# A change to a kernel

A Trainium2 kernel in raw Bass. Each change is traced through the code before it is run; then its result is given, and at the end why.

## The inputs

From the reference program:

~~~python
D_MODEL = 1024
BATCH = 1
SEQ = 256
DEPTH = 1
D_MIX = D_MODEL
RWKV_WIDTH = D_MIX // 2
RWKV_HEAD_DIM = 64
RWKV_HEADS = RWKV_WIDTH // RWKV_HEAD_DIM
DECAY_LORA = 64
ICLR_LORA = 64
GATE_LORA = 128
GLA_V_WIDTH = D_MIX - RWKV_WIDTH
GLA_HEADS = 4
GLA_DV = GLA_V_WIDTH // GLA_HEADS
GLA_DK = GLA_DV // 2
GLA_K_WIDTH = GLA_HEADS * GLA_DK
GLA_GATE_LORA = 16
GLA_TAU = 16.0
GLA_CHUNK = 16
N_GROUPS = 4
EXPERTS_PER_GROUP = 8
N_EXPERTS = N_GROUPS * EXPERTS_PER_GROUP
TOP_K = 2
D_EXPERT = 512
MOE_BLOCK = 128
RMS_EPS = 1e-6
RWKV_GN_EPS = 64e-5
RWKV_SPLITS = (RWKV_WIDTH, RWKV_WIDTH, RWKV_WIDTH, DECAY_LORA, DECAY_LORA, ICLR_LORA, ICLR_LORA, GATE_LORA)
GLA_SPLITS = (GLA_K_WIDTH, GLA_K_WIDTH, GLA_V_WIDTH, GLA_GATE_LORA, GLA_GATE_LORA, GLA_V_WIDTH)
RWKV_COLS = sum(RWKV_SPLITS)
D_IN_PROJ = RWKV_COLS + sum(GLA_SPLITS)
DEPTH_2 = 2
N_EVEN = (DEPTH_2 + 1) // 2
N_ODD = DEPTH_2 // 2
Q_BLOCK = 128
EPS = 1e-6
SB_HEADS = 8
SB_HEAD_DIM = 64
MLA_HEADS = 8
def setup_inputs(seed=0):
    out = dict(first_inputs(seed))
    for name, value in second_inputs(seed + 1).items():
        if name != "x":
            out[name + "_2"] = value
    return out
def setup_inputs(seed=0):
    import zlib
    import numpy as np
    out = dict(_drawn_inputs(seed))
    spreads = {}
    factors = {'rw_ln_b': 4.122,
     'moe_b_coarse': 3.5,
     'moe_b_fine': 3.016,
     'att_q_latent_norm_2': 5.425,
     'att_kv_latent_norm_2': 3.754,
     'att_q_norm_2': 3.385,
     'att_k_norm_2': 4.162,
     'ssm_norm_2': 42.958,
     'ssm_a_re_2': 200.0,
     'dffn_norm_2': 5.68,
     'moe_norm_2': 4.348,
     'ssm_a_im_2': 2.9,
     'ssm_log_dt_2': 2.913,
     'ssm_b_re_2': 2.863,
     'ssm_b_im_2': 3.255,
     'ssm_c_re_2': 2.995,
     'ssm_c_im_2': 2.827}
    for name, (base, spread) in spreads.items():
        noise = np.random.default_rng([zlib.crc32(name.encode()), seed]).standard_normal(out[name].shape)
        drawn = base * np.exp(spread * noise) if base else spread * noise
        out[name] = jnp.asarray(drawn.astype(out[name].dtype))
    for name, factor in factors.items():
        out[name] = (out[name] * factor).astype(out[name].dtype)
    return out
~~~

## The kernel

This version passes the check below. Parts that the changes do not touch are left out, as marked.

~~~python
from contextlib import ExitStack
import numpy as np
import concourse.bass as bass
from concourse import mybir
F32 = mybir.dt.float32
ALU = mybir.AluOpType
ACT = mybir.ActivationFunctionType
AXX = mybir.AxisListType.X
P = 128
T = 256
TT = T // P
D = 1024
KT = D // P
CH = 64
NCH = T // CH
# ... lines 16 to 20 left out
W = NH * HD
# ... lines 22 to 33 left out
N_E1, F1 = 32, 512
# ... lines 35 to 40 stand in the diff
                  ("ln2", 8), ("att", 8), ("qlat", 2), ("kvlat", 1), ("dffn", 8), ("ssm", 8), ("moe", 8),
# ... lines 42 to 44 left out
NPAR = _n
# ... lines 46 to 52 left out
def constants():
# ... lines 54 to 56 left out
    up = same & (r < c)
# ... lines 58 to 65 left out
    k["levf"] = np.concatenate(lev, 1)
    k["levb"] = np.concatenate([m.T for m in lev], 1)
# ... lines 68 to 73 stand in the diff
    k["eye2"] = (r % HD) == i[None, :HD]
    k["causal"] = np.where(c <= r, 0.0, -1e30)
# ... lines 76 to 88 left out
class Ring:
    def __init__(self, banks, filled, emptied, stages):
        self.banks, self.filled, self.emptied = banks, filled, emptied
        self.at, n = {}, 0
        for name, count in stages:
            self.at[name] = n
            n += count
        self.total = n
    def bank(self, n):
        return self.banks[n % 4]
    def claim(self, pe, n):
        if n >= 4:
            pe.wait_ge(self.emptied, n - 3)
        return self.banks[n % 4]
    def take(self, eng, n):
        eng.wait_ge(self.filled, n + 1)
        return self.banks[n % 4]
    def landed(self, eng, n):
        eng.wait_ge(self.emptied, n + 1)
class Own:
    def __init__(self, eng, sem):
        self.eng, self.sem, self.n = eng, sem, 0
    def __call__(self, ins):
        ins.then_inc(self.sem, 1)
        self.n += 1
        return self.n
    def settle(self):
        if self.n:
            self.eng.wait_ge(self.sem, self.n)
def block_kernel(nc, a, out):
    ctx = ExitStack()
    with ctx:
        def sb(name, shape, dt=F32, stack=None):
            return (stack or ctx).enter_context(nc.sbuf_tensor(name, shape, dt))
        def sem(name):
            return ctx.enter_context(nc.semaphore(name))
        par = sb("par", [P, NPAR])
        rows = sb("rows", [P, NROW])
        con = sb("con", [P, NCONST])
        x_sb = sb("x_sb", [P, TT, D])
        xn = sb("xn", [P, TT, D])
        hT = sb("hT", [P, KT, T])
        st = sb("st", [P, 96])
        slot = [sb(f"slot{i}", [P, KT, FC]) for i in range(3)]
        def pcol(name, i=0, n=1):
            o = PAR[name][0] + i
            return par[:, o:o + n]
# ... lines 136 to 138 left out
        def cst(name, i=0, n=None):
            o, m = C0[name]
            n = m if n is None else n
            return con[:, o + i * n:o + i * n + n]
        ident = cst("ident")
        psum = [ctx.enter_context(nc.psum_tensor(f"ps{i}", [P, 512], F32)) for i in range(8)]
# ... lines 145 to 170 left out
        a2 = sb("a2", [P, W], stack=rw)
# ... lines 172 to 188 left out
        X = sca[:, 0, :].rearrange("p (h c) -> p h c", h=NH)
# ... lines 190 to 195 left out
        S = sb("S", [P, NCH, 4, HD], stack=rw)
# ... lines 197 to 201 left out
        lat = sb("lat", [P, TT, 416], stack=att)
# ... lines 203 to 232 left out
        ffn = ExitStack()
        sg = sb("sg", [P, 2, T], stack=ffn)
        hact = sb("hact", [P, 2, 4, T], stack=ffn)
        wr = sb("wr", [P, KT, 48], stack=ffn)
        lg = sb("lg", [P, TT, 36], stack=ffn)
# ... lines 238 to 243 stand in the diff
        lora_in = sem("lora_in")
# ... lines 245 to 247 left out
        slot_in = [sem(f"slot_in{i}") for i in range(6)]
        v_filled, v_emptied = sem("v_filled"), sem("v_emptied")
        s_filled, s_emptied = sem("s_filled"), sem("s_emptied")
# ... lines 251 to 276 left out
        p_ready = sem("p_ready")
# ... lines 278 to 283 stand in the diff
        s5_h = sem("s5_h")
# ... lines 285 to 290 left out
        V = Ring(psum[0:4], v_filled, v_emptied, [
            ("ln1", 4), ("gl_z", 2)]
# ... lines 293 to 310 stand in the diff
            loads[name] = (i, uses[i])
# ... lines 312 to 314 left out
        moe1_use = list(uses)
# ... lines 316 to 321 left out
                use(f"f{u}_{j}", 3 * (u % 2) + j)
# ... lines 323 to 328 stand in the diff
            return slot[i]
        win = a["w_in"][0].rearrange("(t p) n -> p t n", p=P)
        ROOTS = ["ln1", "gla", "kk", "gn", "ln2", "lnf", "att", "lat", "heads", "dffn", "ssm", "moe"]
        NORMS = ["ln1", "ln2", "att", "dffn", "ssm", "moe"]
        block = ctx.enter_context(nc.Block())
# ... lines 334 to 341 stand in the diff
            sp.dma_start(par[:], a["par"]).then_inc(misc_in, 16)
            sp.dma_start(con[:], a["con"]).then_inc(misc_in, 16)
# ... lines 344 to 346 left out
            sp.dma_start(rows[:], a["rows"].partition_broadcast(P)).then_inc(misc_in, 16)
            sp.dma_start(gw2[:], a["gw2"]).then_inc(misc_in, 16)
# ... lines 349 to 352 left out
            sp.wait_ge(mixed, 1)
            sp.dma_start(w2[:], a["w2"]).then_inc(lora_in, 16)
            sp.dma_start(a2[:], a["a2"]).then_inc(lora_in, 16)
            sp.dma_start(g2[:], a["rw_g2"][0]).then_inc(lora_in, 16)
            load("r3", win[:, :, 1536:RW_COLS], V, V.at["rw_p"] + 1)
            wo = a["w_out"][0].rearrange("(t p) n -> p t n", p=P)
            load("o0", wo[:, :, 0:512], V, V.at["rw_p"] + 3)
            load("o1", wo[:, :, 512:1024], V, V.at["rw_p"] + 5)
# ... lines 361 to 375 stand in the diff
            unit(0, g1[0], u1[0], d1[0], None, None)
            unit(1, g1[1], u1[1], d1[1], None, None)
            with sp.Fori(1, N_E1 // 2) as i:
                for s in range(2):
                    e = 2 * i + s
# ... lines 381 to 424 stand in the diff
                    n = 2 * i + s
                    e, c = n // NFC, (n % NFC) * FC
# ... lines 427 to 433 stand in the diff
        @block.tensor
        def _(pe):
            def mm(o, l, r, start=True, stop=True):
                return nc.tensor.matmul(o, l, r, start=start, stop=stop)
# ... lines 438 to 446 left out
            def project_T(o, w, c, width=P):
                for k in range(KT):
                    last = mm(o, w[:, k, c:c + width], hT[:, k, :], k == 0, k == KT - 1)
                return last
# ... lines 451 to 468 left out
            project_T(S_.claim(pe, S_.at["gl_g"])[0:32, 0:T], w, 0, 32).then_inc(S_.filled, 1)
# ... lines 470 to 478 left out
            for d in range(DIRS):
# ... lines 480 to 507 left out
                for e in range(2):
                    b = V.claim(pe, V.at[f"gl{d}_y"] + e)
                    o = 64 * e
                    for t in range(TT):
                        for k in range(2):
                            h, q = 2 * k + e, (2 * t + k) * P
                            for c in range(2):
                                g = 2 * t + c
                                first = g == order[0]
# ... lines 517 to 693 left out
            def out_proj(names, n):
                for c, name in enumerate(names):
                    w = arrived(pe, name)
# ... lines 697 to 728 stand in the diff
            pe.wait_ge(router_in, 16)
            b = V.claim(pe, V.at["route1"])
# ... lines 731 to 737 stand in the diff
            for i in range(2):
# ... lines 739 to 745 left out
            for t in range(TT):
                project(S_.claim(pe, S_.at["sv"] + t)[:, :], w, t, 0, 512).then_inc(S_.filled, 1)
            w = arrived(pe, "a3")
            for t in range(TT):
                project(S_.claim(pe, S_.at["lat"] + t)[:, 0:416], w, t, 0, 416).then_inc(S_.filled, 1)
# ... lines 751 to 780 left out
            for h in range(NH):
# ... lines 782 to 790 left out
                mm(b[:, T:2 * T], cst("after"), lf[:, 1, :]).then_inc(V.filled, 1)
# ... lines 792 to 801 left out
            for h in range(NH):
# ... lines 803 to 813 left out
                nc.tensor.transpose(b[:, 2 * P:3 * P], za[:, 0, T + P:2 * T], ident).then_inc(S_.filled, 1)
# ... lines 815 to 827 left out
            turn(V.at["dffn"])
# ... lines 829 to 835 stand in the diff
            w = arrived(pe, "s0")
# ... lines 837 to 860 left out
            for t in range(TT):
                for c in range(2):
                    for r, ring in ((1, S_), (0, V)):
# ... lines 864 to 867 left out
                        last.then_inc(ring.filled, 1)
# ... lines 869 to 872 left out
            b = V.claim(pe, V.at["route2"])
# ... lines 874 to 880 stand in the diff
            def f(o, i, func, bias=0.0, scale=1.0, **k):
                return nc.scalar.activation(o, i, func, bias=bias, scale=scale, **k)
            def root(name, o, i):
                act.wait_ge(meansq, ROOTS.index(name) + 1)
# ... lines 885 to 898 left out
            for t in range(TT):
                b = S_.take(act, S_.at["gl_og"] + t)
                f(ogs[:, t, :], b[:, :], ACT.Silu).then_inc(S_.emptied, 1)
# ... lines 902 to 926 left out
            for d in range(DIRS):
# ... lines 928 to 944 left out
                for t in range(TT):
# ... lines 946 to 953 left out
# ... lines 954 to 973 stand in the diff
                empty(S_.at["sqk"] + j, (sqkT[:, 2 * j:2 * j + 2, :].rearrange("p a b -> p (a b)"), whole,
# ... lines 975 to 996 left out
            for h in range(NH):
# ... lines 998 to 1004 left out
                if h % 2:
# ... lines 1006 to 1012 stand in the diff
# ... lines 1013 to 1025 left out
            root("moe", st[:, 4:6], st[:, 2:4])
            act.wait_ge(logit_max, 2)
# ... lines 1028 to 1035 stand in the diff
            vec = nc.vector
            def tt(o, x, y, op):
                return vec.tensor_tensor(o, x, y, op)
            def ts(o, x, s1, op0, s2=None, op1=None):
                return vec.tensor_scalar(o, x, s1, s2, op0, op1) if op1 is not None else \
                    vec.tensor_scalar(o, x, s1, None, op0)
            def stt_(o, x, s, y, op0, op1):
                return vec.scalar_tensor_tensor(out=o, in0=x, scalar=s, in1=y, op0=op0, op1=op1)
            def do(ins):
                own(ins)
                own.settle()
            def signal(ins, s, value):
                ins.then_inc(s, 1)
                dve.wait_ge(s, value)
# ... lines 1050 to 1055 left out
            def rooted_(name):
                dve.wait_ge(rooted, ROOTS.index(name) + 1)
            def mean_square(name, i, o, n, eps):
                signal(ts(o, i, 1.0 / n, ALU.mult, eps, ALU.add), meansq, ROOTS.index(name) + 1)
            def norm(name, dst=None):
# ... lines 1061 to 1068 left out
                for t in range(TT):
                    ins = ts((dst or xn)[:, t, :], x_sb[:, t, :], st[:, 6 + t:7 + t], ALU.mult)
                    if t == 0 or dst is not None:
                        own(ins)
                if dst is None:
                    ins.then_inc(normed, 1)
# ... lines 1075 to 1360 left out
            do(ts(st[:, 18:20], st[:, 18:20], 1.0, ALU.add))
            do(tt(st[:, 18:20], st[:, 18:20], st[:, 12:14], ALU.mult))
# ... lines 1363 to 1387 stand in the diff
            turned(V.at["att"], "att")
            S_.landed(dve, S_.at["lat"] + 1)
# ... lines 1390 to 1404 left out
            for k in range(3):
                j = V.at["lat"] + k // 2
                b = V.take(dve, j)
                ins = ts(latT[:, k, :], b[:, (k % 2) * T:(k % 2) * T + T],
                         pcol("qlat", k) if k < 2 else pcol("kvlat"), ALU.mult)
                if k:
                    ins.then_inc(V.emptied, 1)
# ... lines 1412 to 1485 left out
            for h in range(NH):
# ... lines 1487 to 1491 left out
                tt(za[:, 1, T + P:2 * T], b[:, T + P:2 * T], cst("causal"), ALU.add).then_inc(V.emptied, 1)
# ... lines 1493 to 1501 left out
                signal(ts(za[:, 0, T:2 * T], za[:, 0, T:2 * T], st[:, 29:30], ALU.mult), p_ready, h + 1)
            add_out(V.at["wout2"])
# ... lines 1504 to 1511 stand in the diff
# ... lines 1512 to 1586 left out
            for j in range(16):
# ... lines 1588 to 1591 left out
                v0, v1 = vst[:, 0, :], vst[:, 1, :]
# ... lines 1593 to 1631 left out
            vec.tensor_copy(lm[:, :, 0:8], b[:, 0:16].rearrange("p (t c) -> p t c", t=TT)).then_inc(V.emptied, 1)
# ... lines 1633 to 1638 left out
            do(ts(st[:, 18:20], st[:, 18:20], 1.0, ALU.add))
# ... lines 1640 to 1652 stand in the diff
        "ssm_w_glu_2", "moe_router_2", "moe_w_gate_2", "moe_w_up_2", "moe_w_down_2"]
def layout(x):
    col = lambda v: v.reshape(-1, P).T
    f = np.float32
    par = [x["ln1_w"], x["rw_mu"], x["rw_w0_f"], x["rw_w0_b"], x["rw_a0_f"], x["rw_a0_b"], x["rw_k_k"],
# ... lines 1658 to 1667 left out
    for r, (b, c) in enumerate((("ssm_b_re_2", "ssm_c_re_2"), ("ssm_b_im_2", "ssm_c_im_2"))):
        bb = x[b][0].reshape(4, 4, 2, 64, 16)
        cc = x[c][0].reshape(16, 2, 16, 64)
# ... lines 1671 to 1698 left out
~~~

## The check

Each version is built for the chip and then run in the instruction-level simulator with its race detector on. The run must end, and the outputs must be finite and agree with the reference within bounds. A version can fail by a data race, a semaphore race, a deadlock, NaN or inf, wrong values, a read of memory that it has not written, or a refusal by the build. The simulator fills memory that was never written with NaN and refuses most reads of bytes that still belong to an earlier tile. The race detector takes semaphore waits and drains, with what follows from them, as order. Queue order serves between TensorE's matmuls and transposes, except in the row-tile case below; on another engine it does not order a compute instruction's write after an earlier compute instruction's read, whatever the distance. It also counts as data races, when nothing orders them, two engines on one PSUM bank and 32-partition quadrant, reads included; two matmuls from different row tiles of one tiling mode into one bank and quadrant; and two Pool instructions in which different Q7 cores both read or both write the same 16 partitions, the cores being counted from each operand's start partition. A wait on an engine's compute instruction covers its earlier compute instructions. Most reads of SBUF or PSUM bytes last written under another tensor's name are refused, padding included.

## Change 1, to the kernel above

~~~diff
--- before.py
+++ after.py
@@ -35,6 +35,7 @@
 N_E2, F2 = 8, 3584
 FC = 512
 NFC = F2 // FC
+CAP = P
 PAR = {}
 _n = 0
 for _name, _c in (("ln1", 8), ("mu", 15), ("w0", 8), ("a0", 8), ("k_k", 4), ("k_a", 4), ("r_k", 4), ("gb", 4),
@@ -68,6 +69,7 @@
     k["headones"] = (r // HD) == (c // HD)
     t = np.arange(T)
     k["reset"] = np.concatenate([np.tile(t % CH != 0, (P, 1)), np.tile(t % CH != CH - 1, (P, 1))], 1)
+    k["iota"] = np.tile(np.arange(CAP), (P, 1))
     k["before"] = r < c
     k["after"] = r > c
     k["ones"] = np.ones((P, P))
@@ -238,6 +240,17 @@
         lm = sb("lm", [P, TT, 32], stack=ffn)
         top = sb("top", [P, TT, 8], stack=ffn)
         wexp = sb("wexp", [P, TT, N_E1], stack=ffn)
+        msk = sb("msk", [P, TT, N_E1], stack=ffn)
+        rank = sb("rank", [P, TT, N_E1], stack=ffn)
+        cnt = sb("cnt", [P, 2], stack=ffn)
+        over = sb("over", [P, 1], mybir.dt.int32, stack=ffn)
+        sel = sb("sel", [P, 2, TT, CAP], stack=ffn)
+        selT = sb("selT", [CAP, T], stack=ffn)
+        xgT = sb("xgT", [P, 2, KT, CAP], stack=ffn)
+        sgx = sb("sgx", [CAP, FC], stack=ffn)
+        hsb = sb("hsb", [CAP, FC], stack=ffn)
+        hTs = sb("hTs", [P, 4, CAP], stack=ffn)
+        yacc = sb("yacc", [CAP, D], stack=ffn)
         ffn.close()
         misc_in = sem("misc_in")
         x_in = sem("x_in")
@@ -278,6 +291,10 @@
         logit_max = sem("logit_max")
         logit_exp = sem("logit_exp")
         silu_done = sem("silu_done")
+        ranked = sem("ranked")
+        route_known = sem("route_known")
+        gu_read = sem("gu_read")
+        down_read = sem("down_read")
         s5_arg = sem("s5_arg")
         s5_val = sem("s5_val")
         s5_mat = sem("s5_mat")
@@ -293,18 +310,53 @@
             + [(f"gl{d}_{n}", c) for d in range(DIRS) for n, c in (("q", 2), ("h", 2), ("y", 2))]
             + [("rw_p", 8), ("kk", 2)]
             + [(f"rw{d}_{n}", c) for d in range(DIRS) for n, c in (("t0", inv_items), ("t1", inv_items), ("s", 2), ("y", 2))]
-            + [("bonus", 1), ("gate", 2), ("mixT", 4), ("wout", 4), ("ln2", 4), ("route1", 1), ("moe1", 4 * N_E1),
+            + [("bonus", 1), ("gate", 2), ("mixT", 4), ("wout", 4), ("ln2", 4), ("route1", 1), ("rank1", 1),
                ("att", 4), ("lat", 2), ("q_up", 4), ("kv_up", 4), ("stick", 16), ("mla", 8), ("wout2", 4),
                ("dffn", 4), ("ffn", 4 * NFC), ("ssm", 4), ("u", 2), ("s5", 32), ("glu", 4),
-               ("moe", 4), ("route2", 1), ("moe2", 4 * N_E2 * NFC)])
+               ("moe", 4), ("route2", 1), ("rank2", 1)])
         S_ = Ring(psum[4:8], s_filled, s_emptied, [
             ("gl_qk", 2), ("gl_v", 2), ("gl_g", 1), ("gl_og", 2), ("gl0_kt", 1), ("gl1_kt", 1),
             ("vt", 2)]
             + [(f"rw{d}_{n}", c) for d in range(DIRS) for n, c in (("lora", 4), ("t0", 8), ("t1", 8))]
-            + [("moe1", 4 * N_E1), ("sqk", 4), ("sv", 2), ("lat", 2), ("headsT", 8)]
+            + [("sqk", 4), ("sv", 2), ("lat", 2), ("headsT", 8)]
             + [(f"st{h}", 1) for h in range(HP)]
             + [(f"ml{h}", c) for h in range(HP) for c in (3,)]
-            + [("ffn", 4 * NFC), ("glu", 4), ("moe2", 4 * N_E2 * NFC)])
+            + [("ffn", 4 * NFC), ("glu", 4)])
+        class Experts:
+            def __init__(self, name, count, nfc, done, used, last_s):
+                self.name, self.count, self.nfc, self.done, self.used, self.last_s = \
+                    name, count, nfc, done, used, last_s
+                self.hid_filled, self.hid_emptied = sem(name + "_hid_filled"), sem(name + "_hid_emptied")
+                self.out_filled, self.out_emptied = sem(name + "_out_filled"), sem(name + "_out_emptied")
+                self.dense_silu = sem(name + "_dense_silu")
+                self.x_filled, self.x_emptied = sem(name + "_x_filled"), sem(name + "_x_emptied")
+                self.y_filled, self.y_emptied = sem(name + "_y_filled"), sem(name + "_y_emptied")
+                self.z_filled, self.z_emptied = sem(name + "_z_filled"), sem(name + "_z_emptied")
+                self.silu, self.sel_ready = sem(name + "_silu"), sem(name + "_sel_ready")
+                full = self.items(False, False)
+                self.len = len(full)
+                self.first_len = self.len - 1
+                self.back = {n: i - self.len for i, n in enumerate(full)}
+            def items(self, first, last):
+                out = []
+                for c in range(self.nfc):
+                    out += [f"gate{c}"] + [f"hT{c}"] * (not (first and c == 0)) + [f"up{c}"]
+                    if c == self.nfc - 1 and not last:
+                        out += ["ga", "gb"]
+                    if c == min(1, self.nfc - 1):
+                        out += ["selT"]
+                return out
+            def walk(self, eng, expert):
+                expert(0, 0, 2, True, False)
+                base = 2 + self.first_len
+                with eng.Fori(0, self.count // 2 - 1) as i:
+                    expert(i, 1, base + 2 * self.len * i, False, False)
+                    expert(i, 2, base + 2 * self.len * i + self.len, False, False)
+                i = self.count // 2 - 1
+                expert(i, 1, base + 2 * self.len * i, False, True)
+                return base + 2 * self.len * i + self.len - 2
+            def phase(self, k, first):
+                return 2 if first else (2 + self.first_len + (self.len if k == 2 else 0)) % 4
         loads, uses = {}, [0] * 6
         def use(name, i):
             uses[i] += 1
@@ -323,6 +375,15 @@
         for n, i in (("s0", 3), ("s1", 4), ("s2", 5)):
             use(n, i)
         moe2_use = list(uses)
+        moe1 = Experts("moe1", N_E1, 1, 0, moe1_use, S_.at["rw1_t1"] + 7)
+        moe2 = Experts("moe2", N_E2, NFC, N_E1 + NFC, moe2_use, S_.at["glu"] + 3)
+        def either(eng, x, dense, gathered):
+            eng.wait_ge(route_known, 1 if x is moe1 else 2)
+            flag = eng.value_load(over[0:1, 0:1], min_val=0, max_val=1)
+            with eng.If(flag > 0):
+                dense(x)
+            with eng.Else():
+                gathered(x)
         def arrived(eng, name):
             i, n = loads[name]
             eng.wait_ge(slot_in[i], 16 * n)
@@ -334,8 +395,10 @@
         @block.sync
         def _(sp):
             def load(name, src, ring=None, item=None):
-                if ring is not None:
+                if isinstance(ring, Ring):
                     sp.wait_ge(ring.filled, item + 1)
+                elif ring is not None:
+                    sp.wait_ge(ring, item)
                 i, n = loads[name]
                 sp.dma_start(slot[i][:, 0:src.shape[1], 0:src.shape[2]], src).then_inc(slot_in[i], 16)
             sp.dma_start(x_sb[:], a["x"][0].rearrange("(t p) d -> p t d", p=P)).then_inc(x_in, 16)
@@ -361,15 +424,14 @@
             def unit(parity, gate, up, down, vwait, swait):
                 s = 3 * parity
                 if vwait is not None:
-                    sp.wait_ge(v_filled, vwait)
+                    sp.wait_ge(gu_read, vwait)
                 sp.dma_start(slot[s][:], gate.rearrange("(t p) n -> p t n", p=P)).then_inc(slot_in[s], 16)
                 sp.dma_start(slot[s + 1][:], up.rearrange("(t p) n -> p t n", p=P)).then_inc(slot_in[s + 1], 16)
                 if swait is not None:
-                    sp.wait_ge(s_filled, swait)
+                    sp.wait_ge(down_read, swait)
                 sp.dma_start(slot[s + 2][:].rearrange("p a b -> p (a b)").rearrange("p (t n) -> p t n", t=4),
                              down.rearrange("(t p) n -> p t n", p=P)).then_inc(slot_in[s + 2], 16)
             g1, u1, d1 = a["moe_w_gate"][0], a["moe_w_up"][0], a["moe_w_down"][0]
-            v1, s1 = V.at["moe1"], S_.at["moe1"]
             sp.wait_ge(mixed, 2)
             sp.wait_ge(v_filled, V.at["wout"] + 4)
             sp.dma_start(wr[:, :, 0:36], a["wr1"].rearrange("(t p) n -> p t n", p=P)).then_inc(router_in, 16)
@@ -381,44 +443,45 @@
                     unit(s, g1[bass.ds(e, 1), :, :].rearrange("o k n -> (o k) n"),
                          u1[bass.ds(e, 1), :, :].rearrange("o k n -> (o k) n"),
                          d1[bass.ds(e, 1), :, :].rearrange("o k n -> (o k) n"),
-                         v1 + 8 * i + 4 * s - 4, s1 + 8 * i + 4 * s - 4)
+                         2 * i + s - 1, 2 * i + s - 1)
             aw = a["att_w_in_2"][0].rearrange("(t p) n -> p t n", p=P)
-            load("a0", aw[:, :, 0:512], V, v1 + 4 * N_E1 - 5)
+            load("a0", aw[:, :, 0:512], gu_read, N_E1 - 1)
             load("a1", aw[:, :, 512:1024])
-            load("a2", aw[:, :, 1024:1536], S_, s1 + 4 * N_E1 - 5)
-            load("a3", aw[:, :, 1536:1952], V, v1 + 4 * N_E1 - 1)
+            load("a2", aw[:, :, 1024:1536], down_read, N_E1 - 1)
+            load("a3", aw[:, :, 1536:1952], gu_read, N_E1)
             ow = a["att_w_out_2"][0].rearrange("(t p) n -> p t n", p=P)
             load("p0", ow[:, :, 0:512])
-            load("p1", ow[:, :, 512:1024], S_, s1 + 4 * N_E1 - 1)
+            load("p1", ow[:, :, 512:1024], down_read, N_E1)
             sp.wait_ge(mixed, 3)
             sp.dma_start(wq_up[:], a["att_w_q_up_2"][0].rearrange("(t p) n -> p t n", p=P)).then_inc(up_in, 16)
             sp.dma_start(wkv_up[:], a["att_w_kv_up_2"][0]).then_inc(up_in, 16)
             fg, fu, fd = a["dffn_w_gate_2"][0], a["dffn_w_up_2"][0], a["dffn_w_down_2"][0]
-            vf, sf = V.at["ffn"], S_.at["ffn"]
             for u in range(NFC):
                 c = slice(u * FC, u * FC + FC)
                 if u == 0:
                     vw, sw = None, None
                     sp.wait_ge(s_filled, S_.at["sv"] + 2)
                 elif u == 1:
-                    vw, sw = V.at["wout2"] + 4, None
+                    vw, sw = None, None
+                    sp.wait_ge(v_filled, V.at["wout2"] + 4)
                 else:
-                    vw, sw = vf + 4 * (u - 1), sf + 4 * (u - 1)
+                    vw, sw = N_E1 + u - 1, N_E1 + u - 1
                 unit(u % 2, fg[:, c], fu[:, c], fd[c, :], vw, sw)
             sp.wait_ge(mixed, 4)
             sp.dma_start(bT[:], a["bT"]).then_inc(ssm_in, 16)
             sp.dma_start(cT[:], a["cT"]).then_inc(ssm_in, 16)
-            load("s0", a["ssm_w_in_2"][0].rearrange("(t p) n -> p t n", p=P), V, vf + 4 * (NFC - 1) - 1)
+            load("s0", a["ssm_w_in_2"][0].rearrange("(t p) n -> p t n", p=P), gu_read, N_E1 + NFC - 1)
             glu = a["ssm_w_glu_2"][0].rearrange("(t p) n -> p t n", p=P)
             for n, k in (("s1", 0), ("s2", 1)):
                 i, _ = loads[n]
-                sp.wait_ge(s_filled, sf + 4 * (NFC - 1))
+                sp.wait_ge(down_read, N_E1 + NFC - 1)
                 sp.dma_start(slot[i][:].rearrange("p a b -> p (a b)").rearrange("p (t n) -> p t n", t=4),
                              glu[:, :, k * D:k * D + D]).then_inc(slot_in[i], 16)
             g2_, u2_, d2_ = a["moe_w_gate_2"][0], a["moe_w_up_2"][0], a["moe_w_down_2"][0]
-            v2, s2 = V.at["moe2"], S_.at["moe2"]
-            unit(0, g2_[0][:, 0:FC], u2_[0][:, 0:FC], d2_[0][0:FC, :], vf + 4 * NFC, sf + 4 * NFC)
-            unit(1, g2_[0][:, FC:2 * FC], u2_[0][:, FC:2 * FC], d2_[0][FC:2 * FC, :], V.at["glu"] + 4, S_.at["glu"] + 4)
+            unit(0, g2_[0][:, 0:FC], u2_[0][:, 0:FC], d2_[0][0:FC, :], N_E1 + NFC, N_E1 + NFC)
+            sp.wait_ge(v_emptied, V.at["glu"] + 4)
+            sp.wait_ge(s_filled, S_.at["glu"] + 4)
+            unit(1, g2_[0][:, FC:2 * FC], u2_[0][:, FC:2 * FC], d2_[0][FC:2 * FC, :], None, None)
             sp.dma_start(wr[:, :, 0:8], a["moe_router_2"][0].rearrange("(t p) n -> p t n", p=P)).then_inc(router_in, 16)
             with sp.Fori(1, N_E2 * NFC // 2) as i:
                 for s in range(2):
@@ -427,7 +490,7 @@
                     unit(s, g2_[bass.ds(e, 1), :, bass.ds(c, FC)].rearrange("o k n -> (o k) n"),
                          u2_[bass.ds(e, 1), :, bass.ds(c, FC)].rearrange("o k n -> (o k) n"),
                          d2_[bass.ds(e, 1), bass.ds(c, FC), :].rearrange("o k n -> (o k) n"),
-                         v2 + 8 * i + 4 * s - 4, s2 + 8 * i + 4 * s - 4)
+                         N_E1 + NFC + n - 1, N_E1 + NFC + n - 1)
             sp.wait_ge(out_ready, 1)
             sp.dma_start(out[0].rearrange("(t p) d -> p t d", p=P), x_sb[:]).then_inc(out_done, 16)
             sp.wait_ge(out_done, 16)
@@ -697,32 +760,140 @@
                     for t in range(TT):
                         project(V.claim(pe, n + 2 * c + t)[:, :], w, t, 0, 512).then_inc(V.filled, 1)
             out_proj(("o0", "o1"), V.at["wout"])
-            def expert(parity, loaded, name, vn, sn):
+            def expert(parity, loaded, hid, out_, vn, sn):
+                vf, ve, vp = hid
+                sf, se, sp_ = out_
                 gate, up, down = slot[3 * parity:3 * parity + 3]
                 down = down[:].rearrange("p a b -> p (a b)").rearrange("p (t n) -> p t n", t=4)
                 pe.wait_ge(slot_in[3 * parity], 16 * loaded[0])
                 pe.wait_ge(slot_in[3 * parity + 1], 16 * loaded[1])
                 for f in range(4):
-                    pe.wait_ge(V.emptied, vn + f - 3)
-                    b = V.bank(V.at[name] + f)
+                    pe.wait_ge(ve, vn + f - 3)
+                    b = V.bank(vp + f)
                     project_T(b[:, 0:T], gate, f * P)
-                    project_T(b[:, T:2 * T], up, f * P).then_inc(V.filled, 1)
+                    project_T(b[:, T:2 * T], up, f * P).then_inc(vf, 1)
                 pe.wait_ge(slot_in[3 * parity + 2], 16 * loaded[2])
-                pe.wait_ge(V.emptied, vn + 4)
+                pe.wait_ge(ve, vn + 4)
                 for t in range(TT):
                     for c in range(2):
-                        pe.wait_ge(S_.emptied, sn + 2 * t + c - 3)
-                        b = S_.bank(S_.at[name] + 2 * t + c)
+                        pe.wait_ge(se, sn + 2 * t + c - 3)
+                        b = S_.bank(sp_ + 2 * t + c)
                         for f in range(4):
                             last = mm(b[:, :], hact[:, parity, f, t * P:t * P + P],
                                       down[:, f, c * 512:c * 512 + 512], f == 0, f == 3)
-                        last.then_inc(S_.filled, 1)
-            def experts(units, used, name):
-                vn, sn = V.at[name], S_.at[name]
-                with pe.Fori(0, units // 2) as i:
+                        last.then_inc(sf, 1)
+            def dense(x):
+                with pe.Fori(0, x.count * x.nfc // 2) as i:
                     for s in range(2):
-                        k = [used[3 * s + j] + i + 1 for j in range(3)]
-                        expert(s, k, name, vn + 8 * i + 4 * s, sn + 8 * i + 4 * s)
+                        k = [x.used[3 * s + j] + i + 1 for j in range(3)]
+                        expert(s, k, (x.hid_filled, x.hid_emptied, 0), (x.out_filled, x.out_emptied, 0),
+                               8 * i + 4 * s + 4, 8 * i + 4 * s + 4)
+            def gathered(x):
+                def gather(n, b, bank):
+                    for j in range(2):
+                        if n is not None:
+                            pe.wait_ge(x.x_emptied, n + j - 3)
+                        o = psum[(bank + j) % 4]
+                        for k in range(4):
+                            c = (4 * j + k) * P
+                            for t in range(TT):
+                                last = mm(o[:, k * CAP:k * CAP + CAP], xn[:, t, c:c + P], sel[:, b, t, :],
+                                          t == 0, t == 1)
+                        last.then_inc(x.x_filled, 1)
+                def turn_hidden(n, bank, up_item):
+                    pe.wait_ge(x.x_emptied, up_item + 1)
+                    o = psum[bank % 4]
+                    for f in range(4):
+                        last = nc.tensor.transpose(o[:, f * CAP:f * CAP + CAP], hsb[:, f * P:f * P + P], ident)
+                    last.then_inc(x.x_filled, 1)
+                def down_proj(n, c, parity, arrived_, before):
+                    w = slot[3 * parity + 2][:].rearrange("p a b -> p (a b)").rearrange("p (t n) -> p t n", t=4)
+                    pe.wait_ge(slot_in[3 * parity + 2], 16 * arrived_)
+                    pe.wait_ge(x.x_emptied, n + 1)
+                    if c == 0 and before is not None:
+                        pe.wait_ge(x.y_emptied, 2 * before)
+                    for h in range(2):
+                        for f in range(4):
+                            last = mm(psum[4 + h][:, :], hTs[:, f, :], w[:, f, h * 512:h * 512 + 512],
+                                      c == 0 and f == 0, c == x.nfc - 1 and f == 3)
+                        if c == x.nfc - 1:
+                            last.then_inc(x.y_filled, 1)
+                def scatter(e, skip):
+                    pe.wait_ge(x.y_emptied, 2 * e + 2)
+                    for j in range(4):
+                        if not (skip and j < 2):
+                            pe.wait_ge(x.z_emptied, 4 * e + j - 1)
+                        t, c = j // 2, j % 2
+                        mm(psum[6 + j % 2][:, :], selT[:, t * P:t * P + P],
+                           yacc[:, c * 512:c * 512 + 512]).then_inc(x.z_filled, 1)
+                def used(i, k, c, j):
+                    u = k * x.nfc + c
+                    return x.used[3 * (u % 2) + j] + x.nfc * i + u // 2 + 1
+                def one(i, k, base, first, last):
+                    at = {n: j for j, n in enumerate(x.items(first, last))}
+                    ph = x.phase(k, first)
+                    b = k % 2
+                    e = 2 * i + k
+                    for c in range(x.nfc):
+                        par = (k * x.nfc + c) % 2
+                        n = base + at[f"gate{c}"]
+                        if c == 0:
+                            pe.wait_ge(x.x_emptied, 2 if first else base + x.back["gb"] + 1)
+                        pe.wait_ge(x.x_emptied, n - 3) if not (first and c == 0) else None
+                        pe.wait_ge(slot_in[3 * par], 16 * used(i, k, c, 0))
+                        for q in range(KT):
+                            r = mm(psum[(ph + at[f"gate{c}"]) % 4][:, :], xgT[:, b, q, :], slot[3 * par][:, q, :],
+                                   q == 0, q == KT - 1)
+                        r.then_inc(x.x_filled, 1)
+                        if f"hT{c}" in at:
+                            n = base + at[f"hT{c}"]
+                            pe.wait_ge(x.x_emptied, n - 3)
+                            turn_hidden(n, ph + at[f"hT{c}"],
+                                        base + (at[f"up{c - 1}"] if c else x.back[f"up{x.nfc - 1}"]))
+                        n = base + at[f"up{c}"]
+                        if not (first and c == 0):
+                            pe.wait_ge(x.x_emptied, n - 3)
+                        pe.wait_ge(slot_in[3 * par + 1], 16 * used(i, k, c, 1))
+                        for q in range(KT):
+                            r = mm(psum[(ph + at[f"up{c}"]) % 4][:, :], xgT[:, b, q, :], slot[3 * par + 1][:, q, :],
+                                   q == 0, q == KT - 1)
+                        r.then_inc(x.x_filled, 1)
+                        if f"hT{c}" in at:
+                            ki, cc = (k, c - 1) if c else (k - 1, x.nfc - 1)
+                            down_proj(base + at[f"hT{c}"], cc, 1 - par,
+                                      used(i, ki, cc, 2), (e if c else e - 1) if not first else None)
+                        if c == x.nfc - 1 and not last:
+                            pe.wait_ge(x.sel_ready, e + 2)
+                            gather(base + at["ga"], 1 - b, ph + at["ga"])
+                        if c == min(1, x.nfc - 1):
+                            if not first:
+                                scatter(e - 1, k == 1 and isinstance(i, int) and i == 0)
+                            pe.wait_ge(x.x_emptied, base + at["selT"] - 3)
+                            o = psum[(ph + at["selT"]) % 4]
+                            for t in range(TT):
+                                r = nc.tensor.transpose(o[:, t * P:t * P + P], sel[:, b, t, :], ident)
+                            r.then_inc(x.x_filled, 1)
+                pe.wait_ge(x.sel_ready, 1)
+                gather(None, 0, 0)
+                n = x.walk(pe, one)
+                pe.wait_ge(x.x_emptied, n - 3)
+                up_item = n - len(x.items(False, True)) + x.items(False, True).index(f"up{x.nfc - 1}")
+                turn_hidden(n, x.phase(1, False) + len(x.items(False, True)), up_item)
+                i = x.count // 2 - 1
+                down_proj(n, x.nfc - 1, (x.nfc + x.nfc - 1) % 2, used(i, 1, x.nfc - 1, 2), x.count - 1)
+                scatter(x.count - 1, False)
+            def experts(x, rank_item):
+                pe.wait_ge(ranked, 1 if x is moe1 else 2)
+                b = V.claim(pe, rank_item)
+                n = x.count
+                mm(b[:, 0:n], cst("before"), msk[:, 0, 0:n])
+                mm(b[:, n:2 * n], cst("before"), msk[:, 1, 0:n], True, False)
+                mm(b[:, n:2 * n], cst("ones"), msk[:, 0, 0:n], False, True)
+                mm(b[:, 2 * n:3 * n], cst("ones"), msk[:, 0, 0:n], True, False)
+                mm(b[:, 2 * n:3 * n], cst("ones"), msk[:, 1, 0:n], False, True).then_inc(V.filled, 1)
+                V.landed(pe, rank_item)
+                S_.landed(pe, x.last_s)
+                either(pe, x, dense, gathered)
             pe.wait_ge(normed, 2)
             turn(V.at["ln2"])
             V.landed(pe, V.at["ln2"] + 3)
@@ -731,7 +902,7 @@
             for t in range(TT):
                 last = project(b[:, t * 36:t * 36 + 36], wr, t, 0, 36)
             last.then_inc(V.filled, 1)
-            experts(N_E1, moe1_use, "moe1")
+            experts(moe1, V.at["rank1"])
             pe.wait_ge(normed, 3)
             turn(V.at["att"])
             V.landed(pe, V.at["att"] + 3)
@@ -829,7 +1000,8 @@
             V.landed(pe, V.at["dffn"] + 3)
             for u in range(NFC):
                 k = [loads[f"f{u}_{j}"][1] for j in range(3)]
-                expert(u % 2, k, "ffn", V.at["ffn"] + 4 * u, S_.at["ffn"] + 4 * u)
+                expert(u % 2, k, (V.filled, V.emptied, V.at["ffn"]), (S_.filled, S_.emptied, S_.at["ffn"]),
+                       V.at["ffn"] + 4 * u, S_.at["ffn"] + 4 * u)
             pe.wait_ge(normed, 5)
             turn(V.at["ssm"])
             V.landed(pe, V.at["ssm"] + 3)
@@ -874,7 +1046,7 @@
             for t in range(TT):
                 last = project(b[:, t * 8:t * 8 + 8], wr, t, 0, 8)
             last.then_inc(V.filled, 1)
-            experts(N_E2 * NFC, moe2_use, "moe2")
+            experts(moe2, V.at["rank2"])
         @block.scalar
         def _(act):
             own = Own(act, act_own)
@@ -954,20 +1126,33 @@
                     for c in range(2):
                         empty(s + 6 + c, (Hc[:, 2 * t + c].rearrange("p a b -> p (a b)"), lambda b: b[:, 0:256], 1.0))
             root("gn", st[:, 64:80], st[:, 48:64])
-            def gates(base, n):
+            def gates(phase, n, credit, filled, emptied, done):
                 for h in range(4):
-                    act.wait_ge(V.filled, n + h + 1)
-                    act.wait_ge(V.emptied, n + h - 1)
-                    b = V.bank(base + h)
-                    f(sg[:, h % 2, :], b[:, 0:T], ACT.Silu).then_inc(silu_done, 1)
+                    act.wait_ge(filled, n + h + 1)
+                    act.wait_ge(emptied, n + h - 1 + credit)
+                    b = V.bank(phase + h)
+                    f(sg[:, h % 2, :], b[:, 0:T], ACT.Silu).then_inc(done, 1)
+            def dense(x):
+                with act.Fori(0, x.count * x.nfc) as i:
+                    gates(0, 4 * i, 4, x.hid_filled, x.hid_emptied, x.dense_silu)
+            def gathered(x):
+                def one(i, k, base, first, last):
+                    at = {n: j for j, n in enumerate(x.items(first, last))}
+                    ph = x.phase(k, first)
+                    for c in range(x.nfc):
+                        act.wait_ge(x.x_filled, base + at[f"gate{c}"] + 1)
+                        if not (first and c == 0):
+                            up = at[f"up{c - 1}"] if c else x.back[f"up{x.nfc - 1}"]
+                            act.wait_ge(x.x_emptied, base + up + 1)
+                        f(sgx[:, :], psum[(ph + at[f"gate{c}"]) % 4][:, :], ACT.Silu).then_inc(x.silu, 1)
+                x.walk(act, one)
             root("ln2", st[:, 4:6], st[:, 2:4])
             act.wait_ge(logit_max, 1)
             for t in range(TT):
                 f(lg[:, t, 0:4], lg[:, t, 0:4], ACT.Exp, bias=st[:, 10 + t:11 + t], accum_out=st[:, 12 + t:13 + t])
                 f(wexp[:, t, :], lm[:, t, :], ACT.Exp, bias=st[:, 14 + t:15 + t])
                 f(st[:, 18 + t:19 + t], top[:, t, 1:2], ACT.Exp, bias=st[:, 14 + t:15 + t]).then_inc(logit_exp, 1)
-            with act.Fori(0, N_E1) as i:
-                gates(V.at["moe1"], V.at["moe1"] + 4 * i)
+            either(act, moe1, dense, gathered)
             root("lnf", st[:, 4:6], st[:, 2:4])
             root("att", st[:, 4:6], st[:, 2:4])
             for j in range(4):
@@ -1006,7 +1191,7 @@
                     empty(s + 2, (hT[:, 4 + h // 2, :], lambda b: b[:, 0:T], 1.0))
             root("dffn", st[:, 4:6], st[:, 2:4])
             for u in range(NFC):
-                gates(V.at["ffn"], V.at["ffn"] + 4 * u)
+                gates(V.at["ffn"], V.at["ffn"] + 4 * u, 0, V.filled, V.emptied, silu_done)
             root("ssm", st[:, 4:6], st[:, 2:4])
             p16 = lambda i: par16[:, i, :]
             f(p16(0), pcol("ldt", 0, 16), ACT.Exp).then_inc(s5_val, 1)
@@ -1028,8 +1213,7 @@
             for t in range(TT):
                 f(wexp[:, t, 0:8], lm[:, t, 0:8], ACT.Exp, bias=st[:, 14 + t:15 + t])
                 f(st[:, 18 + t:19 + t], top[:, t, 1:2], ACT.Exp, bias=st[:, 14 + t:15 + t]).then_inc(logit_exp, 1)
-            with act.Fori(0, N_E2 * NFC) as i:
-                gates(V.at["moe2"], V.at["moe2"] + 4 * i)
+            either(act, moe2, dense, gathered)
         @block.vector
         def _(dve):
             own = Own(dve, dve_own)
@@ -1363,25 +1547,117 @@
             do(vec.reciprocal(st[:, 20:22], st[:, 18:20]))
             for t in range(TT):
                 top_two(0, 32, t, True)
-            def unit(base, sbase, n, sn, silus, parity, weight):
+            def unit(hid, out_, n, sn, credit, silus, parity, weight):
+                vf, ve, vp, done = hid
+                sf, se, sp_ = out_
                 for f in range(4):
-                    dve.wait_ge(V.filled, n + f + 1)
-                    dve.wait_ge(silu_done, silus + f + 1)
-                    b = V.bank(base + f)
-                    tt(hact[:, parity, f, :], b[:, T:2 * T], sg[:, f % 2, :], ALU.mult).then_inc(V.emptied, 1)
-                dve.wait_ge(S_.emptied, sn)
+                    dve.wait_ge(vf, n + f + 1)
+                    dve.wait_ge(done, silus + f + 1)
+                    b = V.bank(vp + f)
+                    tt(hact[:, parity, f, :], b[:, T:2 * T], sg[:, f % 2, :], ALU.mult).then_inc(ve, 1)
+                dve.sem_inc(gu_read, 1)
+                dve.wait_ge(se, sn + credit)
                 for t in range(TT):
                     for c in range(2):
-                        dve.wait_ge(S_.filled, sn + 2 * t + c + 1)
-                        b = S_.bank(sbase + 2 * t + c)
+                        dve.wait_ge(sf, sn + 2 * t + c + 1)
+                        b = S_.bank(sp_ + 2 * t + c)
                         o = x_sb[:, t, c * 512:c * 512 + 512]
-                        stt_(o, b[:, :], weight(t), o, ALU.mult, ALU.add).then_inc(S_.emptied, 1)
-            with dve.Fori(0, N_E1 // 2) as i:
-                for s in range(2):
-                    e = 2 * i + s
-                    unit(V.at["moe1"], S_.at["moe1"], V.at["moe1"] + 4 * e, S_.at["moe1"] + 4 * e, 4 * e, s,
-                         lambda t: wexp[:, t, bass.ds(e, 1)])
-            dve.wait_ge(S_.emptied, S_.at["moe1"] + 4 * N_E1)
+                        stt_(o, b[:, :], weight(t), o, ALU.mult, ALU.add).then_inc(se, 1)
+                dve.sem_inc(down_read, 1)
+            def dense(x):
+                dve.sem_inc(x.hid_emptied, 4)
+                dve.sem_inc(x.out_emptied, 4)
+                with dve.Fori(0, x.count * x.nfc // 2) as i:
+                    for s in range(2):
+                        u = 2 * i + s
+                        e = u // x.nfc if x.nfc > 1 else u
+                        unit((x.hid_filled, x.hid_emptied, 0, x.dense_silu), (x.out_filled, x.out_emptied, 0),
+                             4 * u, 4 * u, 4, 4 * u, s, lambda t: wexp[:, t, bass.ds(e, 1)])
+                dve.wait_ge(x.out_emptied, 4 + 4 * x.count * x.nfc)
+            def gathered(x):
+                gain = "ln2" if x is moe1 else "moe"
+                def choose(e, b):
+                    for t in range(TT):
+                        ins = ts(sel[:, b, t, :], cst("iota"), rank[:, t, bass.ds(e, 1)], ALU.is_equal)
+                    ins.then_inc(x.sel_ready, 1)
+                def take(n):
+                    dve.wait_ge(x.x_filled, n + 1)
+                def places(n, bank, b):
+                    for j in range(2):
+                        take(n + j)
+                        for k in range(4):
+                            c = 4 * j + k
+                            ins = ts(xgT[:, b, c, :], psum[(bank + j) % 4][:, k * CAP:k * CAP + CAP], pcol(gain, c),
+                                     ALU.mult)
+                        ins.then_inc(x.x_emptied, 1)
+                def outputs(e):
+                    for h in range(2):
+                        dve.wait_ge(x.y_filled, 2 * e + h + 1)
+                        vec.tensor_copy(yacc[:, h * 512:h * 512 + 512], psum[4 + h][:, :]).then_inc(x.y_emptied, 1)
+                def add(e, skip):
+                    if not skip:
+                        dve.wait_ge(x.z_emptied, 4 * e)
+                    for j in range(4):
+                        t, c = j // 2, j % 2
+                        dve.wait_ge(x.z_filled, 4 * e + j + 1)
+                        o = x_sb[:, t, c * 512:c * 512 + 512]
+                        stt_(o, psum[6 + j % 2][:, :], wexp[:, t, bass.ds(e, 1)], o, ALU.mult,
+                             ALU.add).then_inc(x.z_emptied, 1)
+                def one(i, k, base, first, last):
+                    at = {n: j for j, n in enumerate(x.items(first, last))}
+                    ph = x.phase(k, first)
+                    b = k % 2
+                    e = 2 * i + k
+                    if not last:
+                        choose(e + 1, 1 - b)
+                    for c in range(x.nfc):
+                        dve.wait_ge(x.silu, x.nfc * e + c + 1)
+                        dve.sem_inc(x.x_emptied, 1)
+                        if f"hT{c}" in at:
+                            take(base + at[f"hT{c}"])
+                            vec.tensor_copy(hTs[:, :, :].rearrange("p a b -> p (a b)"),
+                                            psum[(ph + at[f"hT{c}"]) % 4][:, :]).then_inc(x.x_emptied, 1)
+                            if not (first and c == 1):
+                                dve.sem_inc(down_read, 1)
+                        take(base + at[f"up{c}"])
+                        tt(hsb[:, :], psum[(ph + at[f"up{c}"]) % 4][:, :], sgx[:, :], ALU.mult).then_inc(x.x_emptied, 1)
+                        dve.sem_inc(gu_read, 1)
+                        if c == 0 and not first:
+                            outputs(e - 1)
+                        if c == x.nfc - 1 and not last:
+                            places(base + at["ga"], ph + at["ga"], 1 - b)
+                        if c == min(1, x.nfc - 1):
+                            if not first:
+                                add(e - 1, k == 1 and isinstance(i, int) and i == 0)
+                            take(base + at["selT"])
+                            vec.tensor_copy(selT[:, :], psum[(ph + at["selT"]) % 4][:, 0:T]).then_inc(x.x_emptied, 1)
+                choose(0, 0)
+                places(0, 0, 0)
+                n = x.walk(dve, one)
+                take(n)
+                vec.tensor_copy(hTs[:, :, :].rearrange("p a b -> p (a b)"),
+                                psum[(x.phase(1, False) + len(x.items(False, True))) % 4][:, :]).then_inc(x.x_emptied, 1)
+                dve.sem_inc(down_read, 1)
+                outputs(x.count - 1)
+                dve.sem_inc(down_read, 1)
+                add(x.count - 1, False)
+                dve.wait_ge(x.z_emptied, 4 * x.count)
+            def ranks(k, x, item):
+                n = x.count
+                own.settle()
+                for t in range(TT):
+                    do(ts(msk[:, t, 0:n], lm[:, t, 0:n], top[:, t, 1:2], ALU.is_ge))
+                signal(vec.memset(st[:, 92:93], 0.0), ranked, k)
+                b = V.take(dve, item)
+                own(vec.tensor_reduce(cnt[:, 0:1], b[:, 2 * n:3 * n], AXX, ALU.max))
+                stt_(rank[:, :, 0:n], b[:, 0:2 * n].rearrange("p (t e) -> p t e", t=TT), 1.0, msk[:, :, 0:n],
+                     ALU.add, ALU.mult).then_inc(V.emptied, 1)
+                V.landed(dve, item)
+                own.settle()
+                do(ts(rank[:, :, 0:n], rank[:, :, 0:n], -1.0, ALU.add))
+                signal(ts(over[:, :], cnt[:, 0:1], CAP + 0.5, ALU.is_ge), route_known, k)
+            ranks(1, moe1, V.at["rank1"])
+            either(dve, moe1, dense, gathered)
             norm("lnf", x_sb)
             signal(tt(x_sb[:, :, :], x_sb[:, :, :], tiled(row("lnf"), TT), ALU.mult), mixed, 3)
             norm("att")
@@ -1504,8 +1780,8 @@
             norm("dffn")
             turned(V.at["dffn"], "dffn")
             for u in range(NFC):
-                unit(V.at["ffn"], S_.at["ffn"], V.at["ffn"] + 4 * u, S_.at["ffn"] + 4 * u, 4 * (N_E1 + u), u % 2,
-                     lambda t: 1.0)
+                unit((V.filled, V.emptied, V.at["ffn"], silu_done), (S_.filled, S_.emptied, S_.at["ffn"]),
+                     V.at["ffn"] + 4 * u, S_.at["ffn"] + 4 * u, 0, 4 * u, u % 2, lambda t: 1.0)
             dve.wait_ge(S_.emptied, S_.at["ffn"] + 4 * NFC)
             signal(vec.memset(st[:, 92:93], 0.0), mixed, 4)
             norm("ssm")
@@ -1640,13 +1916,8 @@
             do(vec.reciprocal(st[:, 20:22], st[:, 18:20]))
             for t in range(TT):
                 top_two(0, 8, t, True)
-            with dve.Fori(0, N_E2 * NFC // 2) as i:
-                for s in range(2):
-                    u = 2 * i + s
-                    e = u // NFC
-                    unit(V.at["moe2"], S_.at["moe2"], V.at["moe2"] + 4 * u, S_.at["moe2"] + 4 * u,
-                         4 * (N_E1 + NFC) + 4 * u, s, lambda t: wexp[:, t, bass.ds(e, 1)])
-            dve.wait_ge(S_.emptied, S_.at["moe2"] + 4 * N_E2 * NFC)
+            ranks(2, moe2, V.at["rank2"])
+            either(dve, moe2, dense, gathered)
             vec.memset(st[:, 92:93], 0.0).then_inc(out_ready, 1)
 _RAW = ["x", "w_in", "rw_g2", "w_out", "moe_w_gate", "moe_w_up", "moe_w_down", "att_w_in_2", "att_w_q_up_2",
         "att_w_kv_up_2", "att_w_out_2", "dffn_w_gate_2", "dffn_w_up_2", "dffn_w_down_2", "ssm_w_in_2",
~~~

### Trace

1. The diff, in order:
 - `CAP = 128` and the constant `iota`.
 - New `ffn` tiles `msk`, `rank`, `cnt`, `over`, `sel`, `selT`, `xgT`, `sgx`, `hsb`, `hTs`, `yacc`.
 - New semaphores `ranked`, `route_known`, `gu_read`, `down_read`.
 - Ring stages: `moe1`/`moe2` removed, `rank1`/`rank2` added.
 - Class `Experts` (items, walk, phase) and `either`, a runtime branch on `over`.
 - Sync engine: `unit` waits on `gu_read`/`down_read` in place of `v_filled`/`s_filled`; the later slot loads likewise.
 - TensorE: `dense`, `gathered`, rank matmuls.
 - ScalarE: `gates` with credit, `gathered` Silu into `sgx`.
 - VectorE: `unit` with `sem_inc`, `dense`, `gathered`, `ranks`.

2. Item numbering. For moe1 (`nfc` 1) the full list is gate0, hT0, up0, ga, gb, selT, so `len` 6 and `first_len` 5. Expert 0 has base 2, expert 1 base 7, expert 2 base 13, expert 3 base 19. `phase` gives 2, 3, 1, 3, equal to base mod 4. For moe2, `len` 24 and `first_len` 23: bases 2, 25, 49, 73; phases 2, 1, 1, 1 match. Bank numbers therefore follow item numbers across the loop.

3. Does the plain `dve.sem_inc(x.x_emptied, 1)` for a gate overtake an earlier copy? The Trainium skill's PSUM page says a sequencer increment does not mean earlier engine work is complete. In moe1 the copy of selT may still be running when the next gate's increment fires. At expert 2 (base 13), TensorE waits 12 for gate (through gb), then 11 and 10 for hT, 12 for up, then 15 in `down_proj`. The value 15 needs selT, gate and hT all counted. The waits whose value could be met in either order (13 for ga) come after 15. No early release results.

4. Rank matmuls. `ones` and `before` sums go into one bank, columns 0:n, n:2n, 2n:3n. Each new group's start clears bits only after the previous group has ended, and the columns are disjoint. `msk` is written by `do`, which settles before `ranked` is raised. `cnt` and `rank` are settled before they are read again. These close.

5. Buffers of the gathered path. `sel[1-b]` is rewritten after VectorE has taken the selT item that read its old contents. `xgT[1-b]` is rewritten after the previous up item was taken. `hsb` is rewritten after the hT item was taken. `hTs` is rewritten after the next hT fill, which on TensorE comes after the earlier `down_proj`. `sgx` is guarded by ScalarE's wait on the earlier up. These are ordered.

6. `gu_read`. VectorE raises it after `take(base + up)`, so both weight slots have been read. Moe1 raises it once per expert: 32. Moe2: 7 × 8 = 56. The counts fit `a3`'s wait `N_E1` and `unit`'s waits.

7. `down_read`, moe2 gathered. At each hT the code runs `if not (first and c == 1): dve.sem_inc(down_read, 1)`. Taking an hT proves that the down projection of the hT *before* it is done, since TensorE issues gate, hT, up, then `down_proj`. The very first hT proves nothing and must be skipped. In moe2 the first hT is c = 1 of expert 0, which is skipped: 5 from expert 0, 7 × 7 = 49, then 2 after the walk. That is 56 = 8 × 7, correct.

8. `down_read`, moe1 gathered. Is the first hT skipped here? With `nfc` 1, expert 0 drops hT0, and c = 1 never occurs. The first hT is hT0 of expert 1, where `first` is False and c is 0, so the exception does not apply. Experts 1 to 31 each add one: 31, plus 2 after the walk, 33 in all. The dense path adds 32, and the waits such as `load("p1", ..., down_read, N_E1)` are built for 32. One increment is early.

9. The consequence at the first trip. In expert 1, VectorE takes item 8 (hT0), copies to `hTs` and raises `down_read` to 1. On TensorE, up0 of expert 1 and then `down_proj` for expert 0 follow; the latter reads `slot[2]` (`1 - par` = 0). On the sync queue, trip i = 1, s = 0 calls `unit` with waits `2*i + s - 1` = 1: `gu_read` reached 1 after expert 0's up, `down_read` is 1 now. It then issues the DMA of expert 2's down matrix into `slot[2]`. Nothing the DMA waited for follows the read of `slot[2]` by expert 0's `down_proj`: TensorE needs the `hTs` copy and up0 before reaching it.

10. Can another wait close this? The gate and up loads just before wait on `gu_read` ≥ 1 and touch other slots. `slot_in[2]` only makes TensorE wait for the load of expert 0, already arrived. Nothing on the sync queue waits for `y_filled`. The offset repeats at every expert: expert 3's down load needs `down_read` 2, raised at expert 2's hT0, while expert 1's `down_proj` lies after that hT0 on TensorE.

11. Is the gathered path taken? `over` is 1 only when an expert has at least 129 of 256 tokens. With 32 experts and two choices the mean is 16, so the gathered path is likely, though the scaled router biases are not fully visible. Should moe1 go dense, its count of 32 is exact, and moe2's 56 is exact on either path.

12. Remaining places: dense credits are 4 with waits shifted by 4, consistent. `scatter` at i = 0 inside the loop waits for values -1 and 0 at j = 0 and 1, which pass. New tiles cost about 23 KiB per partition; the total cannot be formed from the printed lines.

13. Weighing: the early `down_read` in moe1's gathered path leaves a DMA write of `slot[2]` unordered with TensorE's read of it, on every schedule that takes this path. A race detector should report it before any wrong value reaches the output. The forecast is a data race, with doubt over the branch taken.

Verdict before the run: it fails with a data race (chance of passing: 10 in 100).

### Result

The version failed with a data race.

~~~text
RaceCondition: Single-core race (core 0)
READ(slot2) without proper synchronization with prior op WRITE(slot2) that updates slot_in2 to 80, but this READ only waited on slot_in2 >= 64. The prior op is SDMA packets on HWDGE queue of SP (qSPDynamicHW) engines 0,1,2,3,4,5,6,7,8,9,10,11,12,13,14,15 (#27 on engine 0).
Prior Instruction I-104 :  SP DMACopy wait:S[down_read]>=R[SP_tmp_94] out=[dt.float32@slot2_set:[[4096, 128], [1024, 4], [1, 1024]], R64[SP_bcreg0_lo:SP_bcreg0_hi]] in=[dt.float32@in_moe_w_down_set:R[SP_tmp_99][[1024, 128], [131072, 4], [1, 1024]], R64[SP_bcreg0_lo:SP_bcreg0_hi]] queue=qSPDynamicHW mode=Copy oob_is_err=True cce_op=AluOpType.bypass single_packet=False ant_dge_precooked=True  update:S[slot_in2]+=16
Current Instruction I-2482 :  PE Matmult wait:S[moe1_y_emptied]>=R[PE_tmp_2479] out=[dt.float32@ps4_set:[[512, 128], [1, 512]]] in=[dt.float32@slot2_set:[[4096, 128], [1, 512]], dt.float32@hTs_set:[[512, 128], [1, 128]]] start_tensor_calc=True stop_tensor_calc=False tile_size=(128, 128) tile_position=(0, 0) 
~~~

## Trying a fix

Steps 8 and 9 found this fault: SP's I-104, the looped down load, waits on `down_read` and raises `slot_in2` to 80, while PE's I-2482 in `down_proj` (`ps4`, `hTs`) still reads `slot2` at 64. A repair must raise `down_read` only after `y_filled`, 32 times in moe1.

~~~diff
--- before.py
+++ after.py
@@ -1618,5 +1618,5 @@
                             vec.tensor_copy(hTs[:, :, :].rearrange("p a b -> p (a b)"),
                                             psum[(ph + at[f"hT{c}"]) % 4][:, :]).then_inc(x.x_emptied, 1)
-                            if not (first and c == 1):
+                            if x.nfc > 1 and not (first and c == 1):
                                 dve.sem_inc(down_read, 1)
                         take(base + at[f"up{c}"])
@@ -1625,4 +1625,6 @@
                         if c == 0 and not first:
                             outputs(e - 1)
+                            if x.nfc == 1:
+                                dve.sem_inc(down_read, 1)
                         if c == x.nfc - 1 and not last:
                             places(base + at["ga"], ph + at["ga"], 1 - b)
@@ -1638,5 +1640,6 @@
                 vec.tensor_copy(hTs[:, :, :].rearrange("p a b -> p (a b)"),
                                 psum[(x.phase(1, False) + len(x.items(False, True))) % 4][:, :]).then_inc(x.x_emptied, 1)
-                dve.sem_inc(down_read, 1)
+                if x.nfc > 1:
+                    dve.sem_inc(down_read, 1)
                 outputs(x.count - 1)
                 dve.sem_inc(down_read, 1)
~~~

In moe1, `outputs(e - 1)` waits for both halves of the down projection, so `down_read` now follows the reads of the slot. Experts 1 to 31 give 31 and the tail one, 32 in all; moe2 keeps 56. No load needed by the same expert waits on the later increment, so no cycle appears. The race stopped the run before the first `scatter`, whose looped wait is -1 on its first trip, and before moe2; either may hide a second fault. Chance of passing: 72 in 100.

The patched version stopped with an error in the simulator.

~~~text
ValueError: sem-ge-reg wait on semaphore #170 (moe1_z_emptied) compares with register PE_tmp_2520 = -1, which the hardware reads as unsigned 4294967295. A wait value must be between 0 and 2147483647.
~~~

### A second try, on top of the first

The first fault is gone; a second one that it hid now shows. In `scatter`, TensorE waits for `4 * e + j - 1` on `moe1_z_emptied`. Expert 1 calls `scatter(e - 1, ...)` inside `Fori`, so `i` is a register and `skip` is False. With i = 0, k = 1 and j = 0 the register holds 4 * 0 + 0 - 1 = -1, which reads as unsigned 4294967295. Step 12 let that value pass. moe2 has the same slip. A repair must keep every wait positive with its meaning unchanged. VectorE raises `z_emptied` by 2 before `choose(0, 0)`, as the dense path does with its credit of 4, and all three kinds of wait on it rise by 2. The printed `hid_emptied`, `out_emptied`, `x_emptied` and `y_emptied` waits never go below 0.

~~~diff
--- before.py
+++ after.py
@@ -823,5 +823,5 @@
                     for j in range(4):
                         if not (skip and j < 2):
-                            pe.wait_ge(x.z_emptied, 4 * e + j - 1)
+                            pe.wait_ge(x.z_emptied, 4 * e + j + 1)
                         t, c = j // 2, j % 2
                         mm(psum[6 + j % 2][:, :], selT[:, t * P:t * P + P],
@@ -1597,5 +1597,5 @@
                 def add(e, skip):
                     if not skip:
-                        dve.wait_ge(x.z_emptied, 4 * e)
+                        dve.wait_ge(x.z_emptied, 4 * e + 2)
                     for j in range(4):
                         t, c = j // 2, j % 2
@@ -1634,4 +1634,5 @@
                             take(base + at["selT"])
                             vec.tensor_copy(selT[:, :], psum[(ph + at["selT"]) % 4][:, 0:T]).then_inc(x.x_emptied, 1)
+                dve.sem_inc(x.z_emptied, 2)
                 choose(0, 0)
                 places(0, 0, 0)
@@ -1645,5 +1646,5 @@
                 dve.sem_inc(down_read, 1)
                 add(x.count - 1, False)
-                dve.wait_ge(x.z_emptied, 4 * x.count)
+                dve.wait_ge(x.z_emptied, 4 * x.count + 2)
             def ranks(k, x, item):
                 n = x.count
~~~

The smallest wait becomes 1, met by the credit of 2; each later wait still asks for the same adds out of banks 6 and 7, since count and threshold both move by 2. The credit precedes `sel_ready`, hence every gather and scatter, and later increments follow it on VectorE. The rest of moe1 past the first scatter, and all of moe2, have not yet run, so a further hidden fault is the main risk. Chance of passing: 74 in 100.

The patched version passed the check.

The run confirms both patches together, not each hunk, and which way moe2 went is not shown; nothing ran on a chip. The patch cures both faults and gives up only unsafe early refills. "only after `y_filled`" is too strict: a take of the next hT proves it too, as moe2 keeps. "must keep every wait positive" is false: 0 is allowed. `skip` is never True, before the patches as after them: inside the loop `i` is a register, and after it `i` is not 0.

## Why change 1 failed

The rule comes from the code: a down slot may be refilled once its last `down_proj` has read it. Before the change `unit` waited on `s_filled`, which TensorE's last matmul of each output raises, so the DMA followed the reads.

The second rule comes from the run's message: a register wait value must lie between 0 and 2147483647. The old loop added its offsets to ring positions well above 3; a semaphore of its own starts at 0, so where a first wait would go below 0 it needs a credit, or its first waits left out, as those on `x_emptied` are.

A chip could be harmed: by the Trainium skill's DMA page the DMA engines wait on no semaphore, only the issuing sequencer does before dispatch, and here its wait does not hold the DMA back from weights still to be read.

The trace in hindsight. Steps 8 and 9 decided it, and the patched version bears them out.

Step 12 is false on "waits for values -1 and 0 at j = 0 and 1, which pass": the value 0 is legal, but -1 stopped the first try's run. It is also false on "about 23 KiB per partition": the printed new tiles come to 22,028 bytes, 21.5 KiB, or 22,540 with `iota`.

Step 11 guessed the branch; I-2482's `moe1_y_emptied` wait settles that moe1 went the gathered way. Step 13 weighed one fault only; the race report hid a second.

To carry over. When a slot-refill semaphore is raised at a later pipeline stage, find for every unit count the first stage that raises it and check that the slot's last read is already behind it; a skip written for several chunks per expert may never fire with one. Recount the total against the waits built for the other path. Work out each looped wait's value on the first trip as well: it may not be negative.
